# A change to a kernel

A Trainium2 kernel in raw Bass. Each change is traced through the code before it is run; then its result is given, and at the end why.

## The inputs

From the reference program:

~~~python
D_MODEL = 1024
BATCH = 1
SEQ = 1024
DEPTH = 1
ATT_HEADS = 4
ATT_QK_DIM = D_MODEL // 16
ATT_V_DIM = 2 * ATT_QK_DIM
ATT_WIDTH = ATT_HEADS * ATT_V_DIM
Q_COLS = ATT_HEADS * 2 * ATT_QK_DIM
Q_BLOCK = 128
LRU_WIDTH = D_MODEL // 4
LRU_BLOCKS = 4
LRU_BLOCK_DIM = LRU_WIDTH // LRU_BLOCKS
LRU_CONV = 4
LRU_C = 8.0
CONV_WIDTH = D_MODEL // 4
CONV_KERNEL = 31
COL_WIDTHS = (Q_COLS, Q_COLS, ATT_WIDTH, LRU_WIDTH, LRU_WIDTH, CONV_WIDTH, CONV_WIDTH)
IN_COLS = sum(COL_WIDTHS)
SPLIT_POINTS = tuple(sum(COL_WIDTHS[:i + 1]) for i in range(len(COL_WIDTHS) - 1))
V_START = 2 * Q_COLS
V_END = V_START + ATT_WIDTH
D_MIX = ATT_WIDTH + LRU_WIDTH + CONV_WIDTH
N_EXPERTS = 32
TOP_K = 4
D_EXPERT = D_MODEL
SWIGLU_LIMIT = 7.0
SWIGLU_ALPHA = 1.702
MOE_BLOCK = 128
LN_EPS = 1e-5
kernel_name = "hymba_style_diffattn_rglru_conformer_moe_deepnorm"
~~~

The reference program's inputs, by name, type and shape:

~~~text
x: float32 [1, 1024, 1024]
ln_in_g: float32 [1024]
ln_in_b: float32 [1024]
w_in: float32 [1, 1024, 2560]
lam_q1: float32 [1, 64]
lam_k1: float32 [1, 64]
lam_q2: float32 [1, 64]
lam_k2: float32 [1, 64]
subln_g: float32 [1, 128]
lru_conv_w: float32 [1, 4, 256]
lru_conv_b: float32 [1, 256]
lru_wa: float32 [1, 4, 64, 64]
lru_ba: float32 [1, 256]
lru_wx: float32 [1, 4, 64, 64]
lru_bx: float32 [1, 256]
lru_lambda: float32 [1, 256]
cf_conv_w: float32 [1, 31, 256]
cf_conv_b: float32 [1, 256]
cf_ln_g: float32 [1, 256]
cf_ln_b: float32 [1, 256]
w_out: float32 [1, 1024, 1024]
ln1_g: float32 [1, 1024]
ln1_b: float32 [1, 1024]
router_w: float32 [1, 1024, 32]
router_b: float32 [1, 32]
moe_w1: float32 [1, 32, 1024, 2048]
moe_b1: float32 [1, 32, 2048]
moe_w2: float32 [1, 32, 1024, 1024]
moe_b2: float32 [1, 32, 1024]
ln2_g: float32 [1, 1024]
ln2_b: float32 [1, 1024]
~~~

## The kernel

This version passes the check below. Parts that the changes do not touch are left out, as marked.

~~~python
import math
from contextlib import ExitStack
import concourse.bass as bass
from concourse import mybir
F32 = mybir.dt.float32
F32R = mybir.dt.float32r
F16 = mybir.dt.float16
BF16 = mybir.dt.bfloat16
I32 = mybir.dt.int32
U32 = mybir.dt.uint32
ALU = mybir.AluOpType
ACT = mybir.ActivationFunctionType
AX = mybir.AxisListType
P = 128
D = 1024
S = 1024
KT = D // P
TT = S // P
HALF = 512
EPS = 1e-5
ALPHA = 2.0 ** 0.25
HEADS = 4
DK = D // 16
DV = 2 * DK
SCALE = DK ** -0.5
SLOPES = [2.0 ** (-8.0 * (h + 1) / HEADS) for h in range(HEADS)]
LAM_INIT = 0.8 - 0.6 * math.exp(0.0)
MASKED = -1.0e30
GROUP = D // 4
CT = GROUP // P
LRU_TAPS, CF_TAPS = 4, 31
LRU_C = 8.0
EXPERTS = 32
TOP_K = 4
LIMIT = 7.0
SWIGLU_ALPHA = 1.702
CAP = 256
PIECE = 256
HK = KT // 2
PIECES = 12
RAW = 6
POOL_TURN = 3
SPLIT = 4
MAX_BLOCKS = (S * TOP_K + EXPERTS * CAP) // CAP
TABLE = MAX_BLOCKS + 1
TILES = (1, 2)
BIG = 1 << 20
IN_PIECES = ["cf_a", "cf_b", "lru_x", "lru_y", "v0", "v1", "q0", "q1", "k0", "k1"]
IN_COLUMN = {"q0": 0, "q1": 256, "k0": 512, "k1": 768, "v0": 1024, "v1": 1280,
             "lru_x": 1536, "lru_y": 1792, "cf_a": 2048, "cf_b": 2304}
FRONT_SLOTS = 4
ROW_LRU_W, ROW_LRU_B, ROW_BA, ROW_BX, ROW_LAMBDA = 0, 4, 5, 6, 7
ROW_CF_W, ROW_CF_B, ROW_CF_G, ROW_CF_BETA, CHAN_ROWS = 8, 39, 40, 41, 42
def evacuation_jobs():
    jobs = [("dpar", "act")]
    jobs += [(("hT", 0, k), "act" if k % 2 else "dve") for k in range(KT)]
    jobs += [(("in", p, c, 0), "act") for p in ("cf_a", "cf_b") for c in range(CT)]
    jobs += [(("hT", 1, k), "act" if k % 2 else "dve") for k in range(KT)] + [("chan", "act")]
    jobs += [(("in", p, c, 1), "act") for p in ("cf_a", "cf_b") for c in range(CT)]
# ... lines 60 to 83 left out
def hybrid_layer(nc, x, ln_in_g, ln_in_b, w_in, lam_q1, lam_k1, lam_q2, lam_k2, subln_g,
# ... lines 85 to 87 left out
    JOBS = evacuation_jobs()
    NUMBER = {name: n for n, (name, _) in enumerate(JOBS)}
    ORDINAL = {}
    for engine in ("act", "dve"):
        for n, name in enumerate(name for name, by in JOBS if by == engine):
            ORDINAL[name] = n
    READER = dict(JOBS)
    UNITS = [(h, q) for h in range(HEADS) for q in range(TT)]
    h1_rows = nc.dram_tensor("h1_rows", [S, D], F32).ap()
    b1_parts = nc.dram_tensor("b1_parts", [EXPERTS, 2, 2 * D], F32).ap()
    b2_parts = nc.dram_tensor("b2_parts", [EXPERTS, 2, D], F32).ap()
    y_rows = nc.dram_tensor("y_rows", [S * TOP_K + CAP, D], F32).ap()
# ... lines 100 to 107 left out
    with ctx:
        at = {}
        def sb(name, shape, dt=F32):
            tensor = ctx.enter_context(nc.sbuf_tensor(name, shape, dt))
            at[name] = nc.sbuf_base - 4 * math.prod(shape[1:])
            return tensor
        def sem(name):
            return ctx.enter_context(nc.semaphore(name))
        ring = sb("ring", [P, PIECES, KT * PIECE])
        h_res = sb("h_res", [P, TT, D])
        big = sb("big", [P, KT, S])
# ... lines 119 to 121 left out
        def slot(s):
            return ring[:, s, :].rearrange("p (k n) -> p k n", k=KT)
# ... lines 124 to 138 left out
        norm_rows = scr[:, 0:2, :]
# ... lines 140 to 146 left out
        mask, ranks, rows_at = by_expert[:, 0], by_expert[:, 1], by_expert[:, 2]
        mask_b = big[:, 4, 3 * TT * EXPERTS:].bitcast(BF16)[:, 0:TT * EXPERTS].rearrange("p (t e) -> p t e", e=EXPERTS)
        def alias(name, base, base_name, first, shape):
            row = 4 * math.prod(base.shape[2:])
            return nc.alloc_sbuf_tensor_at(name, shape, F32R, offset=at[base_name] + first * row)
        high = alias("high", ring, "ring", 4, [P, SPLIT, HK, HALF])
        low = alias("low", ring, "ring", 8, [P, SPLIT, HK, HALF])
        xT_high, xT_low, act_high, act_low = (
            alias(name, big, "big", 2 * i, [P, KT, CAP]) for i, name in enumerate(("xT_high", "xT_low", "act_high", "act_low")))
        bias_now = alias("bias_now", cfb, "cfb", 0, [P, 2, 2, HALF])
        raw = [ring[:, i, :].rearrange("p (k n) -> p k n", k=HK) for i in range(3)] + \
            [h_res[:, 2 * i:2 * i + 2, :].rearrange("p a (b n) -> p (a b) n", n=HALF) for i in range(3)]
        b1_split = [low[0:EXPERTS, i].rearrange("p k n -> p (k n)") for i in range(2)]
        b2_split = [high[0:EXPERTS, 2].rearrange("p k n -> p (k n)")[:, i * D:(i + 1) * D] for i in range(2)]
        x_rows = ring[:, 3, :].rearrange("p (t d) -> p t d", d=D)
        y_out = lrx
        glu = scr[:, 0, :].rearrange("p (t n) -> p t n", t=2)
        sig = scr[:, 1, :].rearrange("p (t n) -> p t n", t=2)
        lin = scr[:, 3, :].rearrange("p (t n) -> p t n", t=2)
        pick = scr[:, 2, :].bitcast(F16).rearrange("p (t s) -> p t s", t=TT)
        y_got = big[:, :, :].rearrange("p (b k) s -> p b k s", b=2)
        ident = sb("ident", [P, P])
        eps_t = sb("eps_t", [P, 1])
        pad = sb("pad", [P, 16])
        chan_mean = sb("chan_mean", [P, P])
        before = sb("before", [P, P], BF16)
        ones = sb("ones", [P, P], BF16)
        chan = sb("chan", [P, CT, CHAN_ROWS])
        dpar = sb("dpar", [P, 2 * KT + 1])
        ones_r = sb("ones_r", [P, P], F32R)
        gate_w = sb("gate_w", [P, 2, CT, P])
        router = sb("router", [P, KT, EXPERTS])
        router_bias = sb("router_bias", [P, EXPERTS])
        lam_s = sb("lam_s", [P, 8])
        soft = sb("soft", [P, 6, CT])
        decay = sb("decay", [P, 2, CT])
# ... lines 183 to 201 left out
        gates = sb("gates", [P, TT, TOP_K])
# ... lines 203 to 226 left out
        ps = ctx.enter_context(nc.psum_tensor("ps", [P, 8, HALF], F32))
        def bank(name):
            return ps[:, 4 + NUMBER[name] % 4, :]
# ... lines 230 to 236 left out
        norm_loaded = [sem(f"norm_loaded{i}") for i in range(3)]
# ... lines 238 to 290 left out
        high_ready = sem("high_ready")
        low_by_dve = sem("low_by_dve")
        low_by_pool = sem("low_by_pool")
        xT_high_ready = sem("xT_high_ready")
        act_rows = sem("act_rows")
        aT_full = sem("aT_full")
        aT_high_ready = sem("aT_high_ready")
        aT_read = sem("aT_read")
        piece_done = sem("piece_done")
        hidden_read = sem("hidden_read")
        sig_ready = sem("sig_ready")
        swish_step = sem("swish_step")
        y_read = sem("y_read")
        y_stored = sem("y_stored")
        rank_step = sem("rank_step")
        b1_high = sem("b1_high")
        b1_low = sem("b1_low")
        b1_stored = sem("b1_stored")
        bias_loaded = [sem(f"bias_loaded{i}") for i in range(3)]
        ones_r_ready = sem("ones_r_ready")
        got = [sem(f"got{i}") for i in range(8)]
        summed = sem("summed")
        fin_std = sem("fin_std")
        fin_norm = sem("fin_norm")
        fin_normed = sem("fin_normed")
        fin_gain = sem("fin_gain")
        out_ready = sem("out_ready")
        out_stored = sem("out_stored")
        def by_tiles(eng, left, body):
            with eng.If(left < P + 1):
                body(TILES[0])
            with eng.Else():
                body(TILES[1])
        LAST_USE = {p: ("v", TT - 1) if p[0] == "v" else ("in", p, CT - 1, 1) for p in IN_PIECES}
        USES = [sum(n % FRONT_SLOTS == i for n in range(len(IN_PIECES))) for i in range(FRONT_SLOTS)]
        BEFORE = [16 * (uses + 1) for uses in USES]
        PARAM_LOADS = 16 * 17
        def by_pool(n):
            return n % POOL_TURN == POOL_TURN - 1
        def raw_count(g, n):
            return g * (16 * PIECES // RAW) + 16 * (n // RAW + 1)
        def high_count(g, n):
            return g * PIECES + (n + 1)
        def wait_low(eng, g, n):
            if by_pool(n):
                eng.wait_ge(low_by_pool, g * (PIECES // POOL_TURN) + (n // POOL_TURN + 1))
            else:
                eng.wait_ge(low_by_dve, g * (2 * PIECES // POOL_TURN) + (2 * (n // POOL_TURN) + n % POOL_TURN + 1))
        def split_low(eng, ops, g, n):
            eng.wait_ge(high_ready, high_count(g, n))
            ops.tensor_tensor(low[:, n % SPLIT], raw[n % RAW], high[:, n % SPLIT].bitcast(F32),
                              ALU.subtract).then_inc(low_by_pool if by_pool(n) else low_by_dve, 1)
        block = ctx.enter_context(nc.Block())
        def full(eng, name):
            eng.wait_ge(job_full, NUMBER[name] + 1)
        def was_read(eng, name):
            eng.wait_ge(read_by[READER[name]], ORDINAL[name] + 1)
        @block.sync
        def _(sp):
            def w_in_piece(i):
                name = IN_PIECES[i]
                if i >= FRONT_SLOTS:
                    full(sp, LAST_USE[IN_PIECES[i - FRONT_SLOTS]])
                c = IN_COLUMN[name]
                sp.dma_start(slot(i % FRONT_SLOTS), w_in_v[:, :, c:c + PIECE]).then_inc(w_loaded[i % FRONT_SLOTS], 16)
            for i in range(4):
                sp.dma_start(x_in[:, 2 * i:2 * i + 2, :], x_tiles[:, 2 * i:2 * i + 2, :]).then_inc(x_loaded[i], 16)
            for i in range(len(IN_PIECES)):
                w_in_piece(i)
                if i == 1:
                    sp.dma_start(norm_rows[:, 0, :], ln_in_g.partition_broadcast(P)).then_inc(norm_loaded[0], 16)
                    sp.dma_start(norm_rows[:, 1, :], ln_in_b.partition_broadcast(P)).then_inc(norm_loaded[0], 16)
            for i in range(4):
                last = max(n for n in range(len(IN_PIECES)) if n % FRONT_SLOTS == i)
# ... lines 365 to 367 left out
            sp.wait_ge(score_read, 2 * len(UNITS))
            sp.dma_start(norm_rows[:, 0, :], ln1_g[0].partition_broadcast(P)).then_inc(norm_loaded[1], 16)
            sp.dma_start(norm_rows[:, 1, :], ln1_b[0].partition_broadcast(P)).then_inc(norm_loaded[1], 16)
            def expert_piece(e, n):
                p = n % PIECES
                if p < 8:
                    c, kh = (p // 2 % 2) * D + (p // 4) * HALF, p % 2
                    src = w1_v[e, :, HK * kh:HK * (kh + 1), c:c + HALF]
                else:
                    c, kh = (p % 2) * HALF, (p - 8) // 2
                    src = w2_v[e, :, HK * kh:HK * (kh + 1), c:c + HALF]
                if not isinstance(e, int):
                    src = src.rearrange("a p k n -> (a p) k n")
                sp.dma_start(raw[n % RAW], src).then_inc(raw_loaded[n % RAW], 16)
            for t in range(TT):
                sp.wait_ge(h1_ready, t + 1)
                sp.dma_start(h1_tiles[:, t, :], h_res[:, t, :]).then_inc(h1_stored, 16)
            full(sp, ("mix", TT - 1, 1))
            for n in range(3):
# ... lines 387 to 393 left out
            with sp.Fori(0, total) as g:
                now = sp.value_load(expert_i[0:1, bass.ds(g, 1)], min_val=0, max_val=EXPERTS - 1)
                after = sp.value_load(expert_i[0:1, bass.ds(g + 1, 1)], min_val=0, max_val=EXPERTS - 1)
                for n in range(RAW, RAW + PIECES):
                    wait_low(sp, g, n - RAW)
                    expert_piece(bass.ds(now if n < PIECES else after, 1), n)
            sp.wait_ge(y_stored, total * 32 + 32)
            sp.dma_start(norm_rows[:, 0, :], ln2_g[0].partition_broadcast(P)).then_inc(norm_loaded[2], 16)
            wait_low(sp, total, 3)
            sp.dma_start(norm_rows[:, 1, :], ln2_b[0].partition_broadcast(P)).then_inc(norm_loaded[2], 16)
            for i in range(4):
                if i < 3:
                    sp.wait_ge(raw_loaded[3 + i], total * 32 + 16)
                sp.dma_start(h_res[:, 2 * i:2 * i + 2, :], h1_tiles[:, 2 * i:2 * i + 2, :]).then_inc(x_loaded[i], 16)
            for t in range(TT):
                sp.wait_ge(out_ready, t + 1)
                sp.dma_start(out_tiles[:, t, :], h_res[:, t, :]).then_inc(out_stored, 16)
            sp.wait_ge(out_stored, 16 * TT)
            sp.wait_ge(h1_stored, 16 * TT)
        @block.gpsimd
        def _(pool):
            n = [0]
            def step(ins):
                n[0] += 1
                ins.then_inc(pool_step, 1)
                pool.wait_ge(pool_step, n[0])
# ... lines 420 to 442 left out
            nc.gpsimd.tensor_tensor(b1_split[1], b1_rows, b1_split[0].bitcast(F32), ALU.subtract)
            nc.gpsimd.tensor_tensor(b2_split[1], b2_rows, b2_split[0].bitcast(F32), ALU.subtract).then_inc(b1_low, 1)
            pool.wait_ge(norm_loaded[0], 32)
            full(pool, ("hT", 1, KT - 1))
            for t in range(TT):
# ... lines 448 to 451 left out
            step(nc.gpsimd.iota(alibi, pattern=[[1, S]], base=-(S - P), channel_multiplier=-1,
                                allow_small_or_imprecise_dtypes=True))
            step(nc.gpsimd.affine_select(out=alibi, in_=alibi, compare_op=ALU.is_ge, fill=MASKED,
                                         base=S - P, pattern=[[-1, S]], channel_multiplier=1))
            for h in range(HEADS):
                if h >= 2:
                    pool.wait_ge(score_read, 2 * TT * (h - 1))
                nc.gpsimd.tensor_scalar(scr[:, h % 2, :], alibi, SLOPES[h] / SCALE, None,
                                        ALU.mult).then_inc(alibi_ready, 1)
            def held():
                pool.sem_inc(gather_go, 1)
            def gather(g):
                for th in range(2):
                    pool.indirect_dma_start(
                        out=x_rows[:, th, :], out_offset=None, in_=h1_rows[:, :],
                        in_offset=bass.IndirectOffsetOnAxis(ap=token_at[:, th:th + 1], axis=0)
                    ).then_inc(x_got, 16)
            def load_b1(src, half):
                pool.dma_start(bias_now[0:2, :, half, :], src.rearrange("r (a h n) -> r a h n", a=2, h=2)[:, :, half, :])\
                    .then_inc(bias_loaded[half], 16)
            pool.wait_ge(h1_stored, 16 * TT)
            full(pool, ("mix", TT - 1, 1))
            split_low(pool, nc.gpsimd, 0, 0)
            split_low(pool, nc.gpsimd, 0, 1)
            pool.wait_ge(slots_ready, 1)
            gather(0)
            split_low(pool, nc.gpsimd, 0, 2)
            pool.wait_ge(b1_stored, 64)
            load_b1(b1_parts[0, :, :], 0)
            split_low(pool, nc.gpsimd, 0, 3)
            pool.wait_ge(tables_ready, 1)
            total = pool.value_load(ends_i[0:1, EXPERTS - 1:EXPERTS], min_val=EXPERTS, max_val=MAX_BLOCKS)
            with pool.Fori(0, total) as g:
                now = pool.value_load(expert_i[0:1, bass.ds(g, 1)], min_val=0, max_val=EXPERTS - 1)
                after = pool.value_load(expert_i[0:1, bass.ds(g + 1, 1)], min_val=0, max_val=EXPERTS - 1)
                def of(parts, e):
                    return parts[bass.ds(e, 1), :, :].rearrange("a r n -> (a r) n")
                pool.wait_ge(y_read, g * 2 + 2)
                held()
                load_b1(of(b1_parts, now), 1)
                split_low(pool, nc.gpsimd, g, 5)
                pool.wait_ge(xT_full, g * 2 + 2)
                pool.wait_ge(slots_ready, g + 2)
                held()
                gather(g + 1)
                split_low(pool, nc.gpsimd, g, 8)
                pool.wait_ge(piece_done, g * PIECES + 7)
                held()
                pool.dma_start(bias_now[0:2, :, 1, :], of(b2_parts, now).rearrange("r (c n) -> r c n", c=2))\
                    .then_inc(bias_loaded[2], 16)
                load_b1(of(b1_parts, after), 0)
                split_low(pool, nc.gpsimd, g, 11)
                split_low(pool, nc.gpsimd, g, 14)
            pool.wait_ge(xT_read, total * 2 + 2)
            pool.wait_ge(x_got, total * 32 + 32)
            pool.wait_ge(bias_loaded[0], total * 16 + 16)
            pool.wait_ge(y_stored, total * 32 + 32)
            held()
            for t in range(TT):
                if t >= 2:
                    pool.wait_ge(summed, t - 1)
                for k in range(TOP_K):
                    pool.indirect_dma_start(
                        out=y_got[:, t % 2, k, :], out_offset=None, in_=y_rows[0:S * TOP_K, :],
                        in_offset=bass.IndirectOffsetOnAxis(ap=dest_i[:, t, k:k + 1], axis=0)
                    ).then_inc(got[4 * (t % 2) + k], 16)
        @block.scalar
        def _(act):
            n = [0]
            def step(ins):
                n[0] += 1
                ins.then_inc(act_step, 1)
                act.wait_ge(act_step, n[0])
            for dst, src in ((dpar_rows[0:KT, :], ln_in_g.rearrange("(k p) -> k p", p=P)),
                             (dpar_rows[KT:2 * KT, :], ln_in_b.rearrange("(k p) -> k p", p=P)),
                             (dpar_rows[2 * KT:2 * KT + 1, :], subln_g)):
                act.dma_start(dst, src).then_inc(dpar_loaded, 16)
            loads = [
                (chan_rows[ROW_LRU_W:ROW_LRU_W + LRU_TAPS, :], lru_conv_w[0]), (chan_rows[ROW_LRU_B:ROW_LRU_B + 1, :], lru_conv_b),
                (chan_rows[ROW_BA:ROW_BA + 1, :], lru_ba), (chan_rows[ROW_BX:ROW_BX + 1, :], lru_bx),
                (chan_rows[ROW_LAMBDA:ROW_LAMBDA + 1, :], lru_lambda),
# ... lines 533 to 540 left out
            def finish(ins, name):
                ins.then_inc(read_by["act"], 1)
# ... lines 543 to 555 left out
            def hT_read(hf, k):
                full(act, ("hT", hf, k))
                finish(nc.scalar.activation(hT[:, k, hf * HALF:(hf + 1) * HALF], bank(("hT", hf, k)), ACT.Identity,
                                            bias=dpar[:, KT + k:KT + k + 1], scale=dpar[:, k:k + 1]), None)
            for k in range(1, KT, 2):
                hT_read(0, k)
            def in_read(p, c, h):
# ... lines 563 to 573 left out
                else:
                    dst = qT if p[0] == "q" else kT
                    if (p, c, h) == ("q0", 0, 0):
                        act.wait_ge(b1_stored, 64)
                    finish(nc.scalar.copy(dst[:, 2 * int(p[1]) + c, cols], bank(name)), name)
            def v_read(t):
                full(act, ("v", t))
                finish(nc.scalar.copy(v[:, t, :], bank(("v", t))), None)
# ... lines 582 to 623 left out
            for i in range(2):
                act.dma_start(b1_parts[:, i, :], b1_split[i].bitcast(F32)).then_inc(b1_stored, 16)
                act.dma_start(b2_parts[:, i, :], b2_split[i].bitcast(F32)).then_inc(b1_stored, 16)
            for t in range(6):
                v_read(t)
# ... lines 629 to 652 left out
            def exps(u):
                h, q = UNITS[u]
                act.wait_ge(top_ready, u + 1)
                for c in range(2):
                    m = maps[:, u % 2, c, 0:(q + 1) * P]
                    nc.scalar.activation(m, m, ACT.Exp, bias=ntop[:, u % 2, c:c + 1], scale=SCALE,
                                         accum_out=mass[:, u % 2, c:c + 1]).then_inc(exp_ready, 1)
            def map_read(u):
                h, q = UNITS[u]
                for g in range(q // 4 + 1):
                    k = min(4, q + 1 - 4 * g)
                    full(act, ("pT", h, q, g))
                    finish(nc.scalar.copy(pT[:, u % 2, 4 * g:4 * g + k, :],
                                          bank(("pT", h, q, g))[:, 0:k * P].rearrange("p (k q) -> p k q", q=P)), None)
# ... lines 667 to 678 left out
            def h1T_read(t):
                for g in range(2):
                    full(act, ("h1T", t, g))
                    finish(nc.scalar.copy(h1T[:, 4 * g:4 * g + 4, :],
                                          bank(("h1T", t, g)).rearrange("p (k q) -> p k q", q=P)), None)
# ... lines 684 to 692 left out
            def split_high(g, n):
                act.wait_ge(raw_loaded[n % RAW], raw_count(g, n))
                if n >= SPLIT:
                    act.wait_ge(piece_done, g * PIECES + (n - SPLIT + 1))
                nc.scalar.copy(high[:, n % SPLIT], raw[n % RAW]).then_inc(high_ready, 1)
            def xT_read_high(g, th):
                act.wait_ge(xT_full, g * 2 + (th + 1))
                nc.scalar.copy(xT_high[:, :, th * P:(th + 1) * P],
                               ps[:, 4 + 2 * th:6 + 2 * th, :].rearrange("p b (k n) -> p (b k) n", n=P))\
                    .then_inc(xT_high_ready, 1)
            for n in range(3):
                split_high(0, n)
            act.wait_ge(gate_diff, 1)
            nc.scalar.activation(gates[:, :, :], gates[:, :, :], ACT.Exp).then_inc(gate_exp, 1)
            nc.scalar.copy(pad[:, 3:4], eps_t[:, :]).then_inc(y_read, 2)
            nc.scalar.copy(pad[:, 4:5], eps_t[:, :]).then_inc(y_stored, 32)
# ... lines 709 to 713 left out
            with act.Fori(0, total) as g:
                left = act.value_load(left_i[0:1, bass.ds(g, 1)], min_val=-BIG, max_val=BIG)
                row = act.value_load(row_i[0:1, bass.ds(g, 1)], min_val=0, max_val=S * TOP_K)
                def body(tiles):
                    def sigmoid(c):
                        act.wait_ge(hidden_read, g * 4 + (2 * c + 1))
                        if c:
                            act.wait_ge(act_rows, g * 2 + c)
                        nc.scalar.activation(sig[:, 0:tiles, :], glu[:, 0:tiles, :], ACT.Sigmoid,
                                             scale=SWIGLU_ALPHA).then_inc(sig_ready, 1)
                    def aT_read_high(c):
                        act.wait_ge(aT_full, g * 2 + (c + 1))
                        dst = act_high[:, HK * c:HK * (c + 1), 0:tiles * P].rearrange("p k (t n) -> p t k n", n=P)
                        src = ps[:, 4 + 2 * c:4 + 2 * c + tiles, :].rearrange("p t (k n) -> p t k n", n=P)
                        nc.scalar.copy(dst, src).then_inc(aT_high_ready, 1)
                    def y_take(c):
                        act.wait_ge(piece_done, g * PIECES + (11 + c))
                        nc.scalar.copy(y_out[:, 0:tiles, c * HALF:(c + 1) * HALF],
                                       ps[:, 2 * c:2 * c + tiles, :]).then_inc(y_read, 1)
# ... lines 733 to 754 left out
                    if tiles > 1:
                        act.dma_start(y_rows[bass.ds(row + P, P), :], y_out[:, 1, :]).then_inc(y_stored, 16)
                    else:
                        act.sem_inc(y_stored, 16)
                    act.dma_start(y_rows[bass.ds(row, P), :], y_out[:, 0, :]).then_inc(y_stored, 16)
                by_tiles(act, left, body)
            for t in range(TT):
                act.wait_ge(x_loaded[t // 2], 32)
                nc.scalar.mul(h_res[:, t, :], h_res[:, t, :], ALPHA).then_inc(alpha_ready, 1)
            for t in range(TT):
                act.wait_ge(summed, t + 1)
                nc.scalar.activation(std[:, t:t + 1], mv[:, t, 1:2], ACT.Sqrt, bias=eps_t[:, 0:1]).then_inc(fin_std, 1)
                act.wait_ge(fin_norm, t + 1)
                nc.scalar.activation(h_res[:, t, :], h_res[:, t, :], ACT.Identity, bias=shift[:, t:t + 1],
                                     scale=inv[:, t:t + 1]).then_inc(fin_normed, 1)
        @block.vector
        def _(dve):
            V = nc.vector
            n = [0]
            def mark(ins):
                n[0] += 1
                ins.then_inc(dve_step, 1)
            def settle(behind=0):
                dve.wait_ge(dve_step, n[0] - behind)
            def step(ins):
                mark(ins)
                settle()
            def finish(ins):
                ins.then_inc(read_by["dve"], 1)
            V.memset(eps_t[:, :], EPS).then_inc(eps_ready, 1)
            def row_stats(src, t):
                for c in range(2):
                    mark(V.bn_stats(stats[:, t % 2, 6 * c:6 * c + 6], src[:, c * HALF:(c + 1) * HALF]))
                settle()
                return V.bn_aggr(mv[:, t, :], stats[:, t % 2, :])
            def norm_terms(a, b):
                step(V.reciprocal(inv[:, a:b], std[:, a:b]))
                return V.scalar_tensor_tensor(shift[:, a:b], mv[:, a:b, 0], -1.0, inv[:, a:b], ALU.mult, ALU.mult)
# ... lines 793 to 804 left out
            def hT_read(hf, k):
                full(dve, ("hT", hf, k))
                finish(V.tensor_scalar(hT[:, k, hf * HALF:(hf + 1) * HALF], bank(("hT", hf, k)),
                                       dpar[:, k:k + 1], dpar[:, KT + k:KT + k + 1], ALU.mult, ALU.add))
# ... lines 809 to 824 left out
            dve.wait_ge(soft_s, 2)
            V.tensor_scalar(soft[:, 2, :], soft[:, 1, :], 1.0, None, ALU.add).then_inc(soft_s, 1)
            dve.wait_ge(soft_s, 4)
            step(V.tensor_scalar(soft[:, 5, :], soft[:, 2, :], -1.0, 1e-30, ALU.add, ALU.max))
# ... lines 829 to 833 left out
            V.tensor_scalar(decay[:, 0, :], soft[:, 2, :], -LRU_C, None, ALU.mult)
            V.tensor_scalar(decay[:, 1, :], soft[:, 2, :], -2.0 * LRU_C, None, ALU.mult).then_inc(decay_ready, 1)
            dve.wait_ge(lam_s1, 2)
            step(V.tensor_tensor(lam_s[:, 4:5], lam_s[:, 3:4], lam_s[:, 2:3], ALU.subtract))
# ... lines 838 to 842 left out
            settle()
            def tap(out_t, in_t, i, row, back, first_bias=None):
                w = chan[:, i, row:row + 1]
                if first_bias is not None:
                    return V.tensor_scalar(out_t, in_t, w, chan[:, i, first_bias:first_bias + 1], ALU.mult, ALU.add)
                return V.scalar_tensor_tensor(out_t[:, back:], in_t[:, :S - back], w, out_t[:, back:], ALU.mult, ALU.add)
# ... lines 849 to 856 left out
            def lru_conv(i):
                for j in range(LRU_TAPS):
                    ins = tap(xc, lrx[:, i, :], i, ROW_LRU_W + LRU_TAPS - 1 - j, j, None if j else ROW_LRU_B)
                    if j < LRU_TAPS - 1:
                        step(ins)
                    else:
                        ins.then_inc(xc_ready, 1)
            def lru(i):
                dve.wait_ge(decays, i + 1)
                step(V.tensor_scalar(mul, mul, -1.0, 1.0, ALU.mult, ALU.add))
                V.tensor_scalar(mul, mul, 1e-30, None, ALU.max).then_inc(one_minus, 1)
                step(V.tensor_tensor(gx, gx, xc, ALU.mult))
                dve.wait_ge(root, i + 1)
                step(V.tensor_tensor(gx, gx, mul, ALU.mult))
                step(V.tensor_tensor_scan(lrx[:, i, :], ga, gx, 0.0, ALU.mult, ALU.add))
                V.tensor_tensor(lrx[:, i, :], lrx[:, i, :], lry[:, i, :], ALU.mult).then_inc(lru_ready, 1)
# ... lines 873 to 890 left out
            def score_read_unit(u):
# ... lines 892 to 903 left out
                dve.wait_ge(score_read, 2 * u + 2)
                V.tensor_scalar(ntop[:, u % 2, :], top[:, u % 2, :], -SCALE, None, ALU.mult).then_inc(top_ready, 1)
            def combine(u):
                h, q = UNITS[u]
                nk = (q + 1) * P
                dve.wait_ge(exp_ready, 2 * u + 2)
                step(V.reciprocal(rmass[:, u % 4, :], mass[:, u % 2, :]))
                step(V.scalar_tensor_tensor(coef[:, u % 2, :], mass[:, u % 2, 0:1], neg_lam, rmass[:, u % 4, 1:2],
                                            ALU.mult, ALU.mult))
                V.scalar_tensor_tensor(maps[:, u % 2, 0, 0:nk], maps[:, u % 2, 1, 0:nk], coef[:, u % 2, :],
                                       maps[:, u % 2, 0, 0:nk], ALU.mult, ALU.add).then_inc(map_ready, 1)
            def o_read(u):
                h, q = UNITS[u]
                o = oT[:, h, q * P:(q + 1) * P]
                full(dve, ("o", h, q))
                finish(V.tensor_scalar(o, bank(("o", h, q))[:, 0:P], rmass[:, u % 4, 0:1], None, ALU.mult))
                was_read(dve, ("o", h, q))
                V.tensor_tensor_reduce(out=sq_out[:, :], in0=o, in1=o, scale=1.0, scalar=0.0, op0=ALU.mult,
                                       op1=ALU.add, accum_out=o_sq[:, u:u + 1]).then_inc(o_ready, 1)
# ... lines 923 to 939 left out
            def mix_read(t):
# ... lines 941 to 945 left out
                was_read(dve, ("mix", t, 1))
                row_stats(h_res[:, t, :], t).then_inc(mix_mean, 1)
                dve.wait_ge(mix_mean, t + 1)
                dve.wait_ge(mix_std, t + 1)
                norm_terms(t, t + 1).then_inc(mix_norm, 1)
                dve.wait_ge(norm_loaded[1], 32)
                dve.wait_ge(mix_normed, t + 1)
                step(V.tensor_tensor(h_res[:, t, :], h_res[:, t, :], norm_rows[:, 0, :], ALU.mult))
                V.tensor_tensor(h_res[:, t, :], h_res[:, t, :], norm_rows[:, 1, :], ALU.add).then_inc(h1_ready, 1)
            def logit_read(t):
                full(dve, ("logit", t))
                finish(V.tensor_tensor(logits[:, t, :], bank(("logit", t))[:, 0:EXPERTS], router_bias[:, :], ALU.add))
                was_read(dve, ("logit", t))
                step(V.max(best[:, t, :], logits[:, t, :]))
                step(V.max_index(best_at[:, t, :], best[:, t, :], logits[:, t, :]))
# ... lines 961 to 965 left out
            def pick_rows(g, ranks_now):
                wide_s = [P, TT, CAP]
                V.tensor_tensor(pick, iota_s[:, :].unsqueeze(1).broadcast_to(wide_s),
                                ranks_now.unsqueeze(2).broadcast_to(wide_s), ALU.is_equal).then_inc(pick_ready, 1)
            def pick_block(g, expert):
                own = rank_of[:, bass.ds(expert, 1), :].rearrange("p e t -> p (e t)")
                V.tensor_scalar(rank_now[:, :], own, offset_f[:, bass.ds(g, 1)], None, ALU.add).then_inc(rank_step, 1)
                dve.wait_ge(rank_step, g)
                pick_rows(g, rank_now[:, :])
            def slots_read(g):
                dve.wait_ge(slots_full, g + 1)
                V.tensor_copy(token_at[:, :], ps[:, 7, 0:2]).then_inc(slots_ready, 1)
            def xT_read_low(g):
                for th in range(2):
                    dve.wait_ge(xT_high_ready, g * 2 + (th + 1))
                    V.tensor_tensor(xT_low[:, :, th * P:(th + 1) * P],
                                    ps[:, 4 + 2 * th:6 + 2 * th, :].rearrange("p b (k n) -> p (b k) n", n=P),
                                    xT_high[:, :, th * P:(th + 1) * P].bitcast(F32), ALU.subtract).then_inc(xT_read, 1)
# ... lines 984 to 995 left out
            full(dve, "rank")
            mark(V.tensor_copy(ranks, bank("rank")[:, 0:TT * EXPERTS].rearrange("p (t e) -> p t e", e=EXPERTS)))
            finish(V.tensor_copy(count[:, :], bank("rank")[:, TT * EXPERTS:(TT + 1) * EXPERTS]))
            settle()
            step(V.scalar_tensor_tensor(rank_of[:, :, :].rearrange("p e t -> p t e"), ranks, 1.0, mask[:, :, :],
                                        ALU.add, ALU.mult))
            step(V.tensor_scalar(rank_of[:, :, :], rank_of[:, :, :], -1.0, None, ALU.add))
            pick_rows(0, rank_of[:, 0, :])
            was_read(dve, "rank")
            step(V.tensor_scalar(blocks[:, :], count[:, :], float(CAP), 1.0, ALU.is_gt, ALU.add))
            step(V.scalar_tensor_tensor(blocks[:, :], count[:, :], 2.0 * CAP, blocks[:, :], ALU.is_gt, ALU.add))
            step(V.scalar_tensor_tensor(blocks[:, :], count[:, :], 3.0 * CAP, blocks[:, :], ALU.is_gt, ALU.add))
            step(V.tensor_tensor_scan(ends[:, :], ones_t[:, 0:EXPERTS], blocks[:, :], 0.0, ALU.mult, ALU.add))
            mark(V.tensor_tensor(starts[:, :], ends[:, :], blocks[:, :], ALU.subtract))
            mark(V.tensor_copy(ends_i[:, :], ends[0:1, :]))
            table = [P, TABLE, EXPERTS]
            step(V.tensor_tensor(cmp, ends[:, :].unsqueeze(1).broadcast_to(table),
                                 iota_g[:, :].unsqueeze(2).broadcast_to(table), ALU.is_le))
            step(V.tensor_reduce(expert_f[:, :], cmp, AX.X, ALU.add))
            step(V.tensor_scalar(expert_f[:, :], expert_f[:, :], EXPERTS - 1.0, None, ALU.min))
            mark(V.tensor_copy(expert_i[:, :], expert_f[0:1, :]))
            step(V.tensor_tensor(cmp, iota_e[:, :].unsqueeze(1).broadcast_to(table),
                                 expert_f[:, :].unsqueeze(2).broadcast_to(table), ALU.is_equal))
            step(V.tensor_tensor(cmp, cmp, starts[:, :].unsqueeze(1).broadcast_to(table), ALU.mult))
            step(V.tensor_reduce(offset_f[:, :], cmp, AX.X, ALU.add))
            step(V.tensor_tensor(offset_f[:, :], offset_f[:, :], iota_g[:, :], ALU.subtract))
            step(V.tensor_scalar(offset_f[:, :], offset_f[:, :], float(CAP), None, ALU.mult))
            slots_read(0)
            step(V.tensor_tensor(cmp, iota_e[:, :].unsqueeze(1).broadcast_to(table),
                                 expert_f[:, :].unsqueeze(2).broadcast_to(table), ALU.is_equal))
            step(V.tensor_tensor(cmp, cmp, count[:, :].unsqueeze(1).broadcast_to(table), ALU.mult))
            step(V.tensor_reduce(left_f[:, :], cmp, AX.X, ALU.add))
            step(V.tensor_tensor(left_f[:, :], left_f[:, :], offset_f[:, :], ALU.add))
            mark(V.tensor_copy(left_i[:, :], left_f[0:1, :]))
            step(V.tensor_scalar(row_f[:, 0, :], left_f[:, :], float(CAP), None, ALU.min))
            step(V.tensor_tensor_scan(row_f[:, 1, :], ones_t[:, :], row_f[:, 0, :], 0.0, ALU.mult, ALU.add))
            step(V.tensor_tensor(row_f[:, 1, :], row_f[:, 1, :], row_f[:, 0, :], ALU.subtract))
            mark(V.tensor_copy(row_i[:, :], row_f[0:1, 1, :]))
            xT_read_low(0)
            settle()
            V.engine_nop().then_inc(tables_ready, 1)
            step(V.tensor_tensor_scan(first[:, :], ones_t[:, 0:EXPERTS], count[:, :], 0.0, ALU.mult, ALU.add))
            step(V.tensor_tensor(first[:, :], first[:, :], count[:, :], ALU.subtract))
            step(V.tensor_tensor(rows_at[:, :, :], ranks, first[:, :].unsqueeze(1).broadcast_to(wide), ALU.add))
            for k in range(TOP_K):
                step(V.tensor_tensor(cmp[:, 0:TT, :], one_hot[:, k, :, :], rows_at[:, :, :], ALU.mult))
                step(V.tensor_reduce(dest[:, :, k], cmp[:, 0:TT, :], AX.X, ALU.add))
# ... lines 1043 to 1046 left out
            step(V.tensor_tensor(gates[:, :, :], gates[:, :, :], gsum[:, :].unsqueeze(2).broadcast_to([P, TT, TOP_K]), ALU.mult))
            dve.wait_ge(low_by_dve, 3)
            total = dve.value_load(ends_i[0:1, EXPERTS - 1:EXPERTS], min_val=EXPERTS, max_val=MAX_BLOCKS)
            with dve.Fori(0, total) as g:
                left = dve.value_load(left_i[0:1, bass.ds(g, 1)], min_val=-BIG, max_val=BIG)
                after = dve.value_load(expert_i[0:1, bass.ds(g + 1, 1)], min_val=0, max_val=EXPERTS - 1)
                def body(tiles):
                    def clip(c, part):
                        dve.wait_ge(piece_done, g * PIECES + (4 * c + 2 * part + 2))
                        dst = (glu, lin)[part]
                        V.tensor_scalar(dst[:, 0:tiles, :], ps[:, 2 * part:2 * part + tiles, :], LIMIT,
                                        -LIMIT if part else None, ALU.min,
                                        ALU.max if part else ALU.bypass).then_inc(hidden_read, 1)
                    def product(c):
                        dve.wait_ge(sig_ready, g * 2 + (c + 1))
                        V.tensor_tensor(sig[:, 0:tiles, :], sig[:, 0:tiles, :], glu[:, 0:tiles, :],
                                        ALU.mult).then_inc(swish_step, 1)
                        dve.wait_ge(hidden_read, g * 4 + (2 * c + 2))
                        dve.wait_ge(swish_step, g * 2 + (c + 1))
                        V.scalar_tensor_tensor(lin[:, 0:tiles, :], lin[:, 0:tiles, :], 1.0, sig[:, 0:tiles, :],
                                               ALU.add, ALU.mult).then_inc(act_rows, 1)
                    def aT_read_low(c):
                        dve.wait_ge(aT_high_ready, g * 2 + (c + 1))
                        part = act_low[:, HK * c:HK * (c + 1), 0:tiles * P].rearrange("p k (t n) -> p t k n", n=P)
                        src = ps[:, 4 + 2 * c:4 + 2 * c + tiles, :].rearrange("p t (k n) -> p t k n", n=P)
                        rounded = act_high[:, HK * c:HK * (c + 1), 0:tiles * P].bitcast(F32)\
                            .rearrange("p k (t n) -> p t k n", n=P)
                        V.tensor_tensor(part, src, rounded, ALU.subtract).then_inc(aT_read, 1)
# ... lines 1075 to 1079 left out
                    product(0)
                    slots_read(g + 1)
                    split_low(dve, V, g, 7)
                    clip(1, 0)
                    aT_read_low(0)
                    split_low(dve, V, g, 9)
                    clip(1, 1)
                    product(1)
                    split_low(dve, V, g, 10)
                    aT_read_low(1)
                    split_low(dve, V, g, 12)
                    xT_read_low(g + 1)
                    split_low(dve, V, g, 13)
                    split_low(dve, V, g, 15)
                by_tiles(dve, left, body)
            dve.wait_ge(norm_loaded[2], 32)
            for t in range(TT + 1):
                if t < TT:
                    dve.wait_ge(alpha_ready, t + 1)
                    for k in range(TOP_K):
                        dve.wait_ge(got[4 * (t % 2) + k], 16 * (t // 2 + 1))
                        step(V.scalar_tensor_tensor(h_res[:, t, :], y_got[:, t % 2, k, :], gates[:, t, k:k + 1],
                                                    h_res[:, t, :], ALU.mult, ALU.add))
                    row_stats(h_res[:, t, :], t).then_inc(summed, 1)
                    dve.wait_ge(summed, t + 1)
                    dve.wait_ge(fin_std, t + 1)
                    norm_terms(t, t + 1).then_inc(fin_norm, 1)
                if t:
                    dve.wait_ge(fin_normed, t)
                    step(V.tensor_tensor(h_res[:, t - 1, :], h_res[:, t - 1, :], norm_rows[:, 0, :], ALU.mult))
                    V.tensor_tensor(h_res[:, t - 1, :], h_res[:, t - 1, :], norm_rows[:, 1, :], ALU.add).then_inc(out_ready, 1)
        @block.tensor
        def _(pe):
            T = nc.tensor
            def begin(name):
                if NUMBER[name] >= 4:
                    was_read(pe, JOBS[NUMBER[name] - 4][0])
            def end(ins):
                ins.then_inc(job_full, 1)
            pe.wait_ge(const_ready, 1)
            pe.wait_ge(dpar_loaded, 48)
            end(T.transpose(bank("dpar")[:, 0:2 * KT + 1], dpar_rows, ident[0:2 * KT + 1, 0:2 * KT + 1]))
            def hT_write(hf):
                for k in range(KT):
                    begin(("hT", hf, k))
                    for t in range(4):
                        if not k:
                            pe.wait_ge(normed, 4 * hf + t + 1)
                        last = T.transpose(bank(("hT", hf, k))[:, t * P:(t + 1) * P],
                                           h_res[:, 4 * hf + t, k * P:(k + 1) * P], ident[:, :])
                    end(last)
            def loaded(name):
                i = IN_PIECES.index(name)
                pe.wait_ge(w_loaded[i % FRONT_SLOTS], 16 * (i // FRONT_SLOTS + 1))
                return slot(i % FRONT_SLOTS)
            def in_write(p, c, h):
                name = ("in", p, c, h)
                w = loaded(p)
                begin(name)
                for k in range(KT):
                    last = T.matmul(bank(name), w[:, k, c * P:(c + 1) * P], hT[:, k, h * HALF:(h + 1) * HALF],
                                    start=k == 0, stop=k == KT - 1)
                end(last)
            def v_write(t):
                begin(("v", t))
                for c in range(2):
                    w = loaded(f"v{c}")
                    for k in range(KT):
                        last = T.matmul(bank(("v", t))[:, c * PIECE:(c + 1) * PIECE], hT[:, k, t * P:(t + 1) * P],
                                        w[:, k, :], start=k == 0, stop=k == KT - 1)
                end(last)
            def gate_write(i):
                pe.wait_ge(gate_w_loaded, 16 * 2 * CT * 2)
                pe.wait_ge(xc_ready, i + 1)
                for w, wn in enumerate(("a", "x")):
                    for h in range(2):
                        begin(("gate", i, wn, h))
                        end(T.matmul(bank(("gate", i, wn, h)), gate_w[:, w, i, :], xc[:, h * HALF:(h + 1) * HALF],
                                     start=True, stop=True))
            def channel_sum(kind, src):
                for h in range(2):
                    begin((kind, h))
                    if kind == "var":
                        pe.wait_ge(squared, h + 1)
                    for i in range(CT):
                        last = T.matmul(bank((kind, h)), chan_mean[:, :], src[:, i, h * HALF:(h + 1) * HALF],
                                        start=i == 0, stop=i == CT - 1)
                    end(last)
# ... lines 1168 to 1208 left out
            def scores(u):
                h, q = UNITS[u]
                for c in range(2):
                    if u:
                        pe.wait_ge(score_read, 2 * (u - 1) + c + 1)
                    for b in range(q // 4 + 1):
                        nk = min(HALF, (q + 1) * P - b * HALF)
                        last = T.matmul(ps[:, 2 * c + b, 0:nk], qT[DK * c:DK * (c + 1), h, q * P:(q + 1) * P],
                                        kT[DK * c:DK * (c + 1), h, b * HALF:b * HALF + nk], start=True, stop=True)
                    last.then_inc(score_full, 1)
            def attend(u):
                h, q = UNITS[u]
                pe.wait_ge(map_ready, u + 1)
                for g in range(q // 4 + 1):
                    begin(("pT", h, q, g))
                    for k in range(4 * g, min(4 * g + 4, q + 1)):
                        last = T.transpose(bank(("pT", h, q, g))[:, (k % 4) * P:(k % 4 + 1) * P],
                                           maps[:, u % 2, 0, k * P:(k + 1) * P], ident[:, :])
                    end(last)
            def values(u):
                h, q = UNITS[u]
                begin(("o", h, q))
                was_read(pe, ("pT", h, q, q // 4))
                for k in range(q + 1):
                    last = T.matmul(bank(("o", h, q))[:, 0:P], pT[:, u % 2, k, :], v[:, k, h * DV:(h + 1) * DV],
                                    start=k == 0, stop=k == q)
                end(last)
# ... lines 1236 to 1253 left out
            def mix_write(t):
                for c in range(2):
                    begin(("mix", t, c))
                    for i in (2 * c, 2 * c + 1):
                        if not t:
                            pe.wait_ge(w_loaded[i], BEFORE[i])
                        for k in range(KT):
                            src = oT[:, k, :] if k < 4 else lrx[:, k - 4, :] if k < 6 else cfb[:, k - 6, :]
                            last = T.matmul(bank(("mix", t, c))[:, (i % 2) * PIECE:(i % 2 + 1) * PIECE],
                                            src[:, t * P:(t + 1) * P], slot(i)[:, k, :], start=k == 0, stop=k == KT - 1)
                    end(last)
# ... lines 1265 to 1295 left out
            def slots_write(g):
                pe.wait_ge(pick_ready, g + 1)
                for th in range(2):
                    for t in range(TT):
                        last = T.matmul(ps[:, 7, th:th + 1], pick[:, t, th * P:(th + 1) * P], token_no[:, t:t + 1],
                                        start=t == 0, stop=t == TT - 1)
                last.then_inc(slots_full, 1)
            def xT_write(th):
                for k in range(KT):
                    last = T.transpose(ps[:, 4 + 2 * th + k // 4, (k % 4) * P:(k % 4 + 1) * P],
                                       x_rows[:, th, k * P:(k + 1) * P], ident[:, :])
                last.then_inc(xT_full, 1)
# ... lines 1308 to 1350 left out
                    def aT_write(c):
                        pe.wait_ge(act_rows, g * 2 + (c + 1))
                        for t in range(tiles):
                            for k in range(HK):
                                last = T.transpose(ps[:, 4 + 2 * c + t, k * P:(k + 1) * P],
                                                   lin[:, t, k * P:(k + 1) * P], ident[:, :])
                        last.then_inc(aT_full, 1)
# ... lines 1358 to 1376 left out
_OUT = (1, S, D)
def kernel(**inputs):
# ... lines 1379 to 1387 left out
    for name in names:
        a = np.ascontiguousarray(inputs[name])
        arrays[f"in_{name}"] = a
        args.append(nc.dram_tensor(f"in_{name}", a.shape, mybir.dt.from_np(a.dtype), kind="ExternalInput").ap())
    out = nc.dram_tensor("out", _OUT, F32, kind="ExternalOutput").ap()
# ... lines 1393 to 1396 left out
~~~

## The check

Each version is built for the chip and then run in the instruction-level simulator with its race detector on. The run must end, and the outputs must be finite and agree with the reference within bounds. A version can fail by a data race, a semaphore race, a deadlock, NaN or inf, wrong values, a read of memory that it has not written, or a refusal by the build. The simulator fills memory that was never written with NaN and refuses most reads of bytes that still belong to an earlier tile. The race detector takes semaphore waits and drains, with what follows from them, as order. Queue order serves between TensorE's matmuls and transposes, except in the row-tile case below; on another engine it does not order a compute instruction's write after an earlier compute instruction's read, whatever the distance. It also counts as data races, when nothing orders them, two engines on one PSUM bank and 32-partition quadrant, reads included; two matmuls from different row tiles of one tiling mode into one bank and quadrant; and two Pool instructions in which different Q7 cores both read or both write the same 16 partitions, the cores being counted from each operand's start partition. A wait on an engine's compute instruction covers its earlier compute instructions. Most reads of SBUF or PSUM bytes last written under another tensor's name are refused, padding included.

## Change 1, to the kernel above

~~~diff
--- before.py
+++ after.py
@@ -41,6 +41,7 @@
 RAW = 6
 POOL_TURN = 3
 SPLIT = 4
+GOT = 5
 MAX_BLOCKS = (S * TOP_K + EXPERTS * CAP) // CAP
 TABLE = MAX_BLOCKS + 1
 TILES = (1, 2)
@@ -164,7 +165,8 @@
         sig = scr[:, 1, :].rearrange("p (t n) -> p t n", t=2)
         lin = scr[:, 3, :].rearrange("p (t n) -> p t n", t=2)
         pick = scr[:, 2, :].bitcast(F16).rearrange("p (t s) -> p t s", t=TT)
-        y_got = big[:, :, :].rearrange("p (b k) s -> p b k s", b=2)
+        y_got = [big[:, 4 * i:4 * i + 4, :] for i in range(2)] + \
+            [ring[:, 4 + 2 * i:6 + 2 * i, :].rearrange("p s (h d) -> p (s h) d", h=2) for i in range(GOT - 2)]
         ident = sb("ident", [P, P])
         eps_t = sb("eps_t", [P, 1])
         pad = sb("pad", [P, 16])
@@ -308,7 +310,7 @@
         b1_stored = sem("b1_stored")
         bias_loaded = [sem(f"bias_loaded{i}") for i in range(3)]
         ones_r_ready = sem("ones_r_ready")
-        got = [sem(f"got{i}") for i in range(8)]
+        got = [sem(f"got{i}") for i in range(GOT * TOP_K)]
         summed = sem("summed")
         fin_std = sem("fin_std")
         fin_norm = sem("fin_norm")
@@ -471,13 +473,13 @@
                     .then_inc(bias_loaded[half], 16)
             pool.wait_ge(h1_stored, 16 * TT)
             full(pool, ("mix", TT - 1, 1))
+            pool.wait_ge(b1_stored, 64)
+            load_b1(b1_parts[0, :, :], 0)
             split_low(pool, nc.gpsimd, 0, 0)
             split_low(pool, nc.gpsimd, 0, 1)
             pool.wait_ge(slots_ready, 1)
             gather(0)
             split_low(pool, nc.gpsimd, 0, 2)
-            pool.wait_ge(b1_stored, 64)
-            load_b1(b1_parts[0, :, :], 0)
             split_low(pool, nc.gpsimd, 0, 3)
             pool.wait_ge(tables_ready, 1)
             total = pool.value_load(ends_i[0:1, EXPERTS - 1:EXPERTS], min_val=EXPERTS, max_val=MAX_BLOCKS)
@@ -505,16 +507,27 @@
             pool.wait_ge(xT_read, total * 2 + 2)
             pool.wait_ge(x_got, total * 32 + 32)
             pool.wait_ge(bias_loaded[0], total * 16 + 16)
+            pool.wait_ge(low_by_dve, total * 8 + 3)
+            pool.wait_ge(low_by_pool, total * 4 + 1)
             pool.wait_ge(y_stored, total * 32 + 32)
             held()
-            for t in range(TT):
-                if t >= 2:
-                    pool.wait_ge(summed, t - 1)
+            def gather_rows(t):
+                if t >= GOT:
+                    pool.wait_ge(summed, t - GOT + 1)
                 for k in range(TOP_K):
                     pool.indirect_dma_start(
-                        out=y_got[:, t % 2, k, :], out_offset=None, in_=y_rows[0:S * TOP_K, :],
+                        out=y_got[t % GOT][:, k, :], out_offset=None, in_=y_rows[0:S * TOP_K, :],
                         in_offset=bass.IndirectOffsetOnAxis(ap=dest_i[:, t, k:k + 1], axis=0)
-                    ).then_inc(got[4 * (t % 2) + k], 16)
+                    ).then_inc(got[TOP_K * (t % GOT) + k], 16)
+            for t in range(GOT):
+                gather_rows(t)
+            for t in range(TT):
+                if t + GOT < TT:
+                    gather_rows(t + GOT)
+                if not t:
+                    pool.wait_ge(norm_loaded[2], 32)
+                pool.wait_ge(fin_normed, t + 1)
+                nc.gpsimd.tensor_tensor(h_res[:, t, :], h_res[:, t, :], norm_rows[:, 0, :], ALU.mult).then_inc(fin_gain, 1)
         @block.scalar
         def _(act):
             n = [0]
@@ -1008,6 +1021,7 @@
             step(V.tensor_tensor_scan(ends[:, :], ones_t[:, 0:EXPERTS], blocks[:, :], 0.0, ALU.mult, ALU.add))
             mark(V.tensor_tensor(starts[:, :], ends[:, :], blocks[:, :], ALU.subtract))
             mark(V.tensor_copy(ends_i[:, :], ends[0:1, :]))
+            slots_read(0)
             table = [P, TABLE, EXPERTS]
             step(V.tensor_tensor(cmp, ends[:, :].unsqueeze(1).broadcast_to(table),
                                  iota_g[:, :].unsqueeze(2).broadcast_to(table), ALU.is_le))
@@ -1020,7 +1034,6 @@
             step(V.tensor_reduce(offset_f[:, :], cmp, AX.X, ALU.add))
             step(V.tensor_tensor(offset_f[:, :], offset_f[:, :], iota_g[:, :], ALU.subtract))
             step(V.tensor_scalar(offset_f[:, :], offset_f[:, :], float(CAP), None, ALU.mult))
-            slots_read(0)
             step(V.tensor_tensor(cmp, iota_e[:, :].unsqueeze(1).broadcast_to(table),
                                  expert_f[:, :].unsqueeze(2).broadcast_to(table), ALU.is_equal))
             step(V.tensor_tensor(cmp, cmp, count[:, :].unsqueeze(1).broadcast_to(table), ALU.mult))
@@ -1097,16 +1110,15 @@
                 if t < TT:
                     dve.wait_ge(alpha_ready, t + 1)
                     for k in range(TOP_K):
-                        dve.wait_ge(got[4 * (t % 2) + k], 16 * (t // 2 + 1))
-                        step(V.scalar_tensor_tensor(h_res[:, t, :], y_got[:, t % 2, k, :], gates[:, t, k:k + 1],
+                        dve.wait_ge(got[TOP_K * (t % GOT) + k], 16 * (t // GOT + 1))
+                        step(V.scalar_tensor_tensor(h_res[:, t, :], y_got[t % GOT][:, k, :], gates[:, t, k:k + 1],
                                                     h_res[:, t, :], ALU.mult, ALU.add))
                     row_stats(h_res[:, t, :], t).then_inc(summed, 1)
                     dve.wait_ge(summed, t + 1)
                     dve.wait_ge(fin_std, t + 1)
                     norm_terms(t, t + 1).then_inc(fin_norm, 1)
                 if t:
-                    dve.wait_ge(fin_normed, t)
-                    step(V.tensor_tensor(h_res[:, t - 1, :], h_res[:, t - 1, :], norm_rows[:, 0, :], ALU.mult))
+                    dve.wait_ge(fin_gain, t)
                     V.tensor_tensor(h_res[:, t - 1, :], h_res[:, t - 1, :], norm_rows[:, 1, :], ALU.add).then_inc(out_ready, 1)
         @block.tensor
         def _(pe):
~~~

### Trace

1. The diff, in order.
 - `GOT = 5` is a new constant.
 - `y_got` becomes a list of five views: two halves of `big` and three pairs of `ring` slots.
 - `got` grows from 8 to 20 semaphores.
 - On Pool, `load_b1(b1_parts[0, :, :], 0)` and its `b1_stored` wait move ahead of `split_low(pool, nc.gpsimd, 0, 0)`.
 - The Pool tail gains waits on `low_by_dve` and `low_by_pool`. The gathers use `t % GOT`, and Pool multiplies by `norm_rows[:, 0, :]` and increments `fin_gain`.
 - On DVE, `slots_read(0)` moves up to just after the `ends_i` copy.
 - The DVE tail indexes by `GOT`, loses its gain multiply and its `fin_normed` wait, and waits on `fin_gain`.

2. View shapes. A `ring` slot is KT*PIECE = 2048 floats, 8 KiB. `ring[:, 4:6, :]` is [128, 2, 2048]; splitting with h=2 and merging (s h) gives strides 2048 and 1024, so one dim of 4 with step 1024: [128, 4, 1024]. The views cover slots 4-5, 6-7 and 8-9. `big[:, 0:4, :]` and `big[:, 4:8, :]` are the bytes of the old b=0 and b=1. No SBUF is added. `[:, k, :]` is [128, 1024], one row of `y_rows`. The shapes agree.

3. What else lives in slots 4-9? `high` is 4*4*512*4 = 32 KiB from slot 4, so slots 4-7. `low` starts at slot 8 and covers 8-11. `raw[0..2]` are slots 0-2 and `x_rows` is slot 3. So the new gathers overwrite all of `high` and half of `low`. Could a split or a matmul still be touching them?
 - Splits before the loop: n=0,1,3 increment `low_by_dve`, and n=2 increments `low_by_pool`.
 - Per trip, Pool does 5, 8, 11, 14: four. The remaining numbers among 4..15 are eight, and `wait_low`'s formula gives the same eight.
 - Finals are therefore 8*total+3 and 4*total+1, exactly the two new waits. Every split of the last trip, 12 to 15 included, has ended.
 - Each split first waited `high_ready`, so the ACT writes of `high` for 12..15 precede it. `split_high(g, 15)` waits `piece_done` at g*12+12, so every PE read of the last trip precedes too.

 The slots are free when the first gather is issued. Even where Pool itself wrote `low`, the semaphore wait stands between.

4. Names. The gather writes under `ring`, and DVE reads under `ring` after the `got` wait. Nothing reads `high` or `low` afterwards. For `big`, the writes by gather come first likewise; the `xT_read`, `x_got`, `bias_loaded` and `y_stored` waits are retained.

5. Gather reuse by hand. t=0..4 are issued with no wait, on semaphores 0..19, each to 16. In the loop, t=0 issues row 5: it waits `summed` >= 1, writes view 0, and brings semaphores 0..3 to 32. DVE row 5 waits 16*(5//5+1) = 32. Row 7 waits `summed` >= 3 and uses view 2. DVE increments `summed` for a row only after four `step`s that settle, so its reads of the view are over, and it had already seen 16 before a second 16 can begin. There is neither a mixed count nor a write over a read. `dest_i` is written by DVE before its loop (lines 1043 to 1046 are left out), and the new wait on `low_by_dve` covers earlier DVE work.

6. Can the tail wait on itself? Pool t=0: row 5 needs `summed` 1, then `norm_loaded[2]` 32, then `fin_normed` 1. DVE row 0 sums, raises `summed` 1, gets `fin_std` 1 from ACT, and raises `fin_norm` 1; ACT then raises `fin_normed` 1. Pool multiplies, `fin_gain` 1. Pool t=1 needs `summed` 2 for row 6, and DVE raises this in row 1 before asking `fin_gain` >= 1. Row 7 needs `summed` 3, which DVE reaches after `fin_gain` 1, already given. Last trip: DVE at t=8 waits `fin_gain` 8, given after `fin_normed` 8. ACT asks only `summed` and `fin_norm`. It advances throughout.

7. The multiply on Pool. Operands are SBUF fp32 with partition start 0, legal for GpSimd. ACT's write of `h_res[:, t, :]` is before it by `fin_normed`; both halves of `norm_rows` are before it by `norm_loaded[2]` 32. DVE's bias add, which reads and writes the same row, waits `fin_gain` t. Each row is touched by one Pool instruction, so the Trainium skill's warning that consecutive Pool instructions are no barrier between Q7 cores has no pair to bite on; the shared operand `norm_rows[:, 0, :]` is read by the same core for the same partitions. `fin_gain` was declared but has no other increment in the printed lines. DVE still waits `norm_loaded[2]` itself for row 1 of `norm_rows`.

8. The new waits before the last `held()`. No waiter of `gather_go` is in the printed lines. Could the increment be needed for DVE's split 15? That split needs `high_ready` from ACT and a raw load from SP. The old code already waited `y_stored` total*32+32, the end of ACT's last body, before this `held()`. Printed lines show no dependence of split 15 on the fourth increment.

9. `load_b1` moved earlier. `bias_now` is 8 KiB over `cfb`. Its last printed reader is `mix_write`, k=6,7; `full(pool, ("mix", TT - 1, 1))` stands immediately ahead of the moved load, and PE's last matmul implies the writers of `cfb` are finished. The `b1_stored` 64 wait moved along with the DMA, so `b1_parts` in DRAM is complete. `bias_loaded[0]` still receives 16 first, then 16 per trip. Does some routing scratch sit in `cfb` after the mix? Definitions at lines 124 to 146 are partly left out. `cmp` is used after the old `slots_read(0)` too, concurrently with the old load, so it is not there.

10. `slots_read(0)` moved earlier. `pick_rows(0, ...)` precedes it on DVE, raising `pick_ready` 1, which is what `slots_write(0)` waits for in the printed lines. Between the new place and the old, DVE raised only `dve_step`, so no other engine's step printed here depends on those instructions. Pending marks on `starts` and `ends_i` are settled by the next `step`, whose wait is for the full `n[0]`; `cmp`'s input `ends` came from a `step`. `token_at` has its first write here, and gather(0) waits `slots_ready` 1.

11. Earlier gather(0) means an earlier `xT_write`, into banks 4 to 7. Bank 7 is read by `slots_read(0)`. Gather(0) follows `slots_ready`, and the transposes need the gathered rows, so that read is done. The rank bank's last DVE read was the `count` copy, before `slots_read(0)`. The DVE table work now running beside the transposes reads only SBUF, so no PSUM bank is shared. `x_rows`, slot 3, was last read by `mix_write`, already waited.

12. Semaphores: 12 more. The printed and left-out declarations span about 90 lines, and there are the 256 on the core, of which some are reserved; the Trainium skill gives that figure of 256. A refusal looks remote.

13. Weighing. The riskiest new access is the first gathers into slots 4-9 over `high` and `low`; `pool.wait_ge(low_by_dve, total * 8 + 3)` with its `low_by_pool` companion closes it. Residual doubt lies in left-out aliases of `cfb` and slot 3 and in a possible `gather_go` waiter. A pass is expected; a data race would be the next guess.

Verdict before the run: it passes the check (chance of passing: 87 in 100).

### Result

The version passed the check.

## Why change 1 passed

A near version failed with a data race:

~~~text
RaceCondition: Single-core race (core 0)
WRITE(ring) without proper synchronization with prior op READ(high_49) which is Pool instruction #352, but this WRITE is only synchronized with Pool instructions through #351. The current op is SDMA packets on SWDGE queue 0 (qPoolDynamic) engines 0,1,2,3,4,5,6,7,8,9,10,11,12,13,14,15 (#188 on engine 0).
Prior Instruction I-487 :  PL TensorTensor wait:S[high_ready]>=R[Pool_tmp_484] out=[dt.float32r@low_50_set+4096:[[8192, 128], [1, 2048]]] in=[dt.float32@ring_set+4096:[[24576, 128], [1, 2048]], dt.float32@high_49_set+4096:[[8192, 128], [1, 2048]]] op=AluOpType.subtract  update:S[low_by_pool]++1
[cut]
~~~

From that version to this one:

~~~diff
--- before.py
+++ after.py
@@ -474,4 +474,6 @@
             pool.wait_ge(h1_stored, 16 * TT)
             full(pool, ("mix", TT - 1, 1))
+            pool.wait_ge(b1_stored, 64)
+            load_b1(b1_parts[0, :, :], 0)
             split_low(pool, nc.gpsimd, 0, 0)
             split_low(pool, nc.gpsimd, 0, 1)
@@ -479,6 +481,4 @@
             gather(0)
             split_low(pool, nc.gpsimd, 0, 2)
-            pool.wait_ge(b1_stored, 64)
-            load_b1(b1_parts[0, :, :], 0)
             split_low(pool, nc.gpsimd, 0, 3)
             pool.wait_ge(tables_ready, 1)
@@ -509,4 +509,5 @@
             pool.wait_ge(bias_loaded[0], total * 16 + 16)
             pool.wait_ge(low_by_dve, total * 8 + 3)
+            pool.wait_ge(low_by_pool, total * 4 + 1)
             pool.wait_ge(y_stored, total * 32 + 32)
             held()
@@ -1021,4 +1022,5 @@
             mark(V.tensor_tensor(starts[:, :], ends[:, :], blocks[:, :], ALU.subtract))
             mark(V.tensor_copy(ends_i[:, :], ends[0:1, :]))
+            slots_read(0)
             table = [P, TABLE, EXPERTS]
             step(V.tensor_tensor(cmp, ends[:, :].unsqueeze(1).broadcast_to(table),
@@ -1033,5 +1035,4 @@
             step(V.tensor_tensor(offset_f[:, :], offset_f[:, :], iota_g[:, :], ALU.subtract))
             step(V.tensor_scalar(offset_f[:, :], offset_f[:, :], float(CAP), None, ALU.mult))
-            slots_read(0)
             step(V.tensor_tensor(cmp, iota_e[:, :].unsqueeze(1).broadcast_to(table),
                                  expert_f[:, :].unsqueeze(2).broadcast_to(table), ALU.is_equal))
~~~

The riskiest access is the first gathers into `ring` slots 4 to 9, the bytes of `high` and of half of `low`. The last trip's splits still read `high` and write `low` there. `pool.wait_ge(low_by_dve, total * 8 + 3)` covers the splits counted on that semaphore: three before the loop, which Pool issues (n = 0, 1, 3), and DVE's eight per trip. `pool.wait_ge(low_by_pool, total * 4 + 1)` covers the rest, all issued by Pool: one before the loop (n = 2) and four per trip.

The second line looks redundant, since Pool issues both the splits and the gathers. The near version lacked it and failed. Its message names a Pool `TensorTensor` that reads `high_49`, writes `low_50` and increments `low_by_pool`, against a `WRITE(ring)` by SDMA packets on the SWDGE queue, synchronized with Pool instructions only "through #351" while the split is #352. So an earlier place in Pool's queue did not order the DMA's write after the split's read; a wait on the split's own semaphore does. That rule comes from the message, and the check's text says the like of two compute instructions: queue order outside TensorE "does not order a compute instruction's write after an earlier compute instruction's read".

PE's reads of `high` and `low` end before `y_take` can store, and `y_stored` is waited. The other differing hunks only move `load_b1` and `slots_read(0)`; the message names neither.

On a chip. No chip run of this version is shown, and a pass in the simulator leaves that open.

The trace in hindsight. The forecast was right. Step 3 decided it: it recounted 8*total+3 and 4*total+1 and said of Pool's own split that "the semaphore wait stands between", which is what the near version lacked. The counts hold: n = 5, 8, 11, 14 are Pool's four per trip, and the other eight of 4 to 15 are DVE's. Steps 8 and 9 rested partly on left-out lines, for a possible waiter of `gather_go` and for the aliases of `cfb`; the pass settles both for the checker, as it does the slot 3 doubt of step 13.

To carry over. When a DMA issued from Pool is given a buffer that Pool's own compute instructions just read or wrote, check for a wait on those instructions' semaphore at their final count; a place earlier in the same queue does not order the DMA after them.
